# Rotary position embedding over eight batches, computed in float16

A Trainium2 kernel in Tile, and a series of changes to it. Each change is traced through the code, then its result is given.

For each batch, a gpsimd DMA loads 16 rows per partition into one of five `xt` slots and casts f32 to f16 on the way. `rotate` runs three vector instructions per call: the swapped halves times signed sines into `v`, the tile times cosines in place, and the sum of the two. Batch 0 is rotated in two pieces, rows 0:2 and rows 2:16, and its row 0 goes out early through `first`, which follows `opening`, a small write of zeros, by a `Sync` edge. Stores cast back to f32 on the gpsimd queue, while the last two rows of batch 7 go through the f32 buffer `tail` and the sync queue. Tile's dependency tracking orders tile accesses and slot reuse, and manual `NoSync` edges fix the issue order of the early gpsimd transfers.

## The reference

~~~python
import numpy as np
def setup_inputs():
    batch, seq_len, num_heads, head_dim = (8, 2048, 16, 64)
    return {'x': np.random.randn(batch, seq_len, num_heads, head_dim).astype(np.float32), 'cos': np.random.randn(seq_len, head_dim // 2).astype(np.float32), 'sin': np.random.randn(seq_len, head_dim // 2).astype(np.float32)}
def reference(x: np.ndarray, cos: np.ndarray, sin: np.ndarray) -> np.ndarray:
    head_dim = x.shape[-1]
    x1 = x[..., :head_dim // 2].copy()
    x2 = x[..., head_dim // 2:].copy()
    cos = cos[None, :, None, :].copy()
    sin = sin[None, :, None, :].copy()
    out1 = x1 * cos - x2 * sin
    out2 = x1 * sin + x2 * cos
    return np.concatenate([out1, out2], axis=-1).astype(np.float32)
import numpy as _np_drawn
_drawn = setup_inputs
def setup_inputs():
    _np_drawn.random.seed(165775339)
    return _drawn()
~~~

## The kernel

This version passes the check below.

~~~python
from contextlib import ExitStack
import concourse.bass as bass
import concourse.tile as tile
from concourse import bass_utils, mybir
from concourse._compat import with_exitstack
@with_exitstack
def kernel_body(
    ctx: ExitStack,
    tc: tile.TileContext,
    x: bass.AP,
    cos: bass.AP,
    sin: bass.AP,
    out: bass.AP,
):
    nc = tc.nc
    f16 = mybir.dt.float16
    f32 = mybir.dt.float32
    B, S, H, D = x.shape
    Dh = D // 2
    P = nc.NUM_PARTITIONS
    J = S // P
    NBUF = 5
    const_pool = ctx.enter_context(tc.tile_pool(name="rope_const", bufs=1))
    io_pool = ctx.enter_context(tc.tile_pool(name="rope_io", bufs=NBUF))
    tmp_pool = ctx.enter_context(tc.tile_pool(name="rope_tmp", bufs=1))
    JA = 2
    tail = const_pool.tile([P, JA, H, D], f32)
    sin_f = const_pool.tile([P, J, Dh], f32)
    cos_f = const_pool.tile([P, J, Dh], f32)
    cos_h = const_pool.tile([P, J, Dh], f16)
    sin_h = const_pool.tile([P, J, D], f16)
    nc.sync.dma_start(out=sin_f, in_=sin.rearrange("(p j) d -> p j d", j=J))
    nc.sync.dma_start(out=cos_f, in_=cos.rearrange("(p j) d -> p j d", j=J))
    loads = []
    def load(b):
        xt = io_pool.tile([P, J, H, D], f16)
        dma = nc.gpsimd.dma_start(
            out=xt.rearrange("p j h d -> p (j h d)"),
            in_=x[b].rearrange("(p j) h d -> p (j h d)", j=J),
        )
        loads.append(dma)
        return xt
    def store(b, xt, j0=0):
        return nc.gpsimd.dma_start(
            out=out[b].rearrange("(p j) h d -> p j (h d)", j=J)[:, j0:J, :].rearrange("p j f -> p (j f)"),
            in_=xt[:, j0:J, :, :].rearrange("p j h d -> p (j h d)"),
        )
    def rotate(xt, j0, j1):
        v = tmp_pool.tile([P, J, H, D], f16)
        n = j1 - j0
        js = slice(j0, j1)
        shape = [P, n, H, 2, Dh]
        sin_b = sin_h[:, js, :].rearrange("p j (e d) -> p j e d", e=2).unsqueeze(2).to_broadcast(shape)
        cos_b = cos_h[:, js, :].unsqueeze(2).to_broadcast([P, n, 2 * H, Dh])
        xe = xt[:, js, :, :].rearrange("p j h (e d) -> p j h e d", e=2)
        nc.vector.tensor_mul(
            out=v[:, js, :, :].rearrange("p j h (e d) -> p j h e d", e=2),
            in0=xe[:, :, :, ::-1, :],
            in1=sin_b,
        )
        xw = xt[:, js, :, :].rearrange("p j h (e d) -> p j (h e) d", d=Dh)
        nc.vector.tensor_mul(out=xw, in0=xw, in1=cos_b)
        xa = xt[:, js, :, :].rearrange("p j h d -> p (j h d)")
        nc.vector.tensor_add(out=xa, in0=xa, in1=v[:, js, :, :].rearrange("p j h d -> p (j h d)"))
    tiles = [load(0)]
    opening = nc.gpsimd.dma_start(
        out=out[0].rearrange("(p j) h d -> p j (h d)", j=J)[0:P, 0, 0:1],
        in_=nc.const_aps.tensor(0.0, [P, 1], f32),
        allow_slow_non_contiguous=True,
    )
    tiles.append(load(1))
    nc.scalar.copy(out=sin_h[:, :, Dh:D], in_=sin_f)
    nc.scalar.mul(out=sin_h[:, :, 0:Dh], in_=sin_f, mul=-1.0)
    nc.scalar.copy(out=cos_h, in_=cos_f)
    rotate(tiles[0], 0, JA)
    def part(b, j0, j1):
        return (
            out[b].rearrange("(p j) h d -> p j (h d)", j=J)[:, j0:j1, :].rearrange("p j f -> p (j f)"),
            tiles[b][:, j0:j1, :, :].rearrange("p j h d -> p (j h d)"),
        )
    def store_rows(b, j0, j1):
        dst, src = part(b, j0, j1)
        return nc.gpsimd.dma_start(out=dst, in_=src)
    first = store_rows(0, 0, 1)
    tc.add_manual_dep(
        first.ins,
        opening.ins.name,
        mybir.DependencyInfo(mybir.DependencyClass.Sync, mybir.DependencyReason.DATA),
        reason="the result replaces the zeros",
    )
    ring = [loads[0], opening, loads[1], first]
    for b in range(2, NBUF):
        tiles.append(load(b))
        ring.append(loads[b])
    for a, b in zip(ring[1:], ring[:-1]):
        tc.add_manual_dep(
            a.ins,
            b.ins.name,
            mybir.DependencyInfo(mybir.DependencyClass.NoSync, mybir.DependencyReason.DATA),
            reason="order of the ring",
        )
    for b in range(B):
        rotate(tiles[b], JA if b == 0 else 0, J)
        if b < B - 1:
            st = store(b, tiles[b], 1 if b == 0 else 0)
            if b == 0:
                tc.add_manual_dep(
                    st.ins,
                    first.ins.name,
                    mybir.DependencyInfo(mybir.DependencyClass.NoSync, mybir.DependencyReason.DATA),
                    reason="order of the ring",
                )
        if b + NBUF < B:
            tiles.append(load(b + NBUF))
    dst, src = part(B - 1, 0, 9)
    gate = nc.gpsimd.dma_start(out=dst, in_=src)
    dst, src = part(B - 1, 9, J - JA)
    rest = nc.gpsimd.dma_start(out=dst, in_=src)
    tc.add_manual_dep(
        rest.ins,
        gate.ins.name,
        mybir.DependencyInfo(mybir.DependencyClass.NoSync, mybir.DependencyReason.DATA),
        reason="order of the ring",
    )
    dst, src = part(B - 1, J - JA, J)
    nc.scalar.copy(out=tail.rearrange("p j h d -> p (j h d)"), in_=src)
    end = nc.sync.dma_start(out=dst, in_=tail.rearrange("p j h d -> p (j h d)"))
    tc.add_manual_dep(
        end.ins,
        gate.ins.name,
        mybir.DependencyInfo(mybir.DependencyClass.Sync, mybir.DependencyReason.DATA),
        reason="the last rows go out behind this part",
    )
_INS = ['x', 'cos', 'sin']
_OUTS = [((8, 2048, 16, 64), 'float32')]
def kernel(**inputs):
    import numpy as _np
    import concourse.bacc as _bacc
    import concourse.tile as _tile
    from concourse import mybir as _mybir
    from concourse.bass_utils import run_bass_kernel_spmd as _run
    nc = _bacc.Bacc("TRN2", target_bir_lowering=False, num_devices=1)
    arrays, args = {}, []
    for name in _INS:
        a = _np.ascontiguousarray(inputs[name])
        if a.dtype.kind in "iu":
            a = a.astype(_np.int64)
        arrays[f"in_{name}_dram"] = a
        args.append(nc.dram_tensor(f"in_{name}_dram", a.shape, _mybir.dt.from_np(a.dtype), kind="ExternalInput").ap())
    for i, (shape, dtype) in enumerate(_OUTS):
        dt = _mybir.dt.from_np(_np.dtype(dtype))
        args.append(nc.dram_tensor(f"out_{i}_dram", shape, dt, kind="ExternalOutput").ap())
    with _tile.TileContext(nc) as tc:
        kernel_body(tc, *args)
    r = _run(nc, [arrays], core_ids=[0])
    got = tuple(r.results[0][f"out_{i}_dram"] for i in range(len(_OUTS)))
    return got[0]
~~~

## The check

Each version is built for the chip and then run in the instruction-level simulator with its race detector on. The run must end, and the outputs must be finite and agree with the reference within bounds. A version can fail by a data race (a PSUM bank conflict among them), a semaphore race, a deadlock, NaN or inf, wrong values, a read of memory that it has not written, or a refusal by the build. The simulator fills memory that was never written with NaN and refuses most reads of bytes that still belong to an earlier tile. Tile gives a tile its slot at its first write; tiles of one tag take their slots in the order in which the code first writes them, while other ready work may be reordered; a deadlock over slots is found when the kernel is built.

## Change 1, to the kernel above

~~~diff
--- before.py
+++ after.py
@@ -24,19 +24,25 @@
     io_pool = ctx.enter_context(tc.tile_pool(name="rope_io", bufs=NBUF))
     tmp_pool = ctx.enter_context(tc.tile_pool(name="rope_tmp", bufs=1))
     JA = 2
-    tail = const_pool.tile([P, JA, H, D], f32)
+    head = const_pool.tile([P, JA, H, D], f32)
+    x0 = x[0].rearrange("(p j) h d -> p j (h d)", j=J)
     sin_f = const_pool.tile([P, J, Dh], f32)
     cos_f = const_pool.tile([P, J, Dh], f32)
     cos_h = const_pool.tile([P, J, Dh], f16)
     sin_h = const_pool.tile([P, J, D], f16)
     nc.sync.dma_start(out=sin_f, in_=sin.rearrange("(p j) d -> p j d", j=J))
+    nc.sync.dma_start(
+        out=head.rearrange("p j h d -> p (j h d)"),
+        in_=x0[:, 0:JA, :].rearrange("p j f -> p (j f)"),
+    )
     nc.sync.dma_start(out=cos_f, in_=cos.rearrange("(p j) d -> p j d", j=J))
     loads = []
     def load(b):
         xt = io_pool.tile([P, J, H, D], f16)
+        j0 = JA if b == 0 else 0
         dma = nc.gpsimd.dma_start(
-            out=xt.rearrange("p j h d -> p (j h d)"),
-            in_=x[b].rearrange("(p j) h d -> p (j h d)", j=J),
+            out=xt[:, j0:J, :, :].rearrange("p j h d -> p (j h d)"),
+            in_=x[b].rearrange("(p j) h d -> p j (h d)", j=J)[:, j0:J, :].rearrange("p j f -> p (j f)"),
         )
         loads.append(dma)
         return xt
@@ -69,6 +75,10 @@
         allow_slow_non_contiguous=True,
     )
     tiles.append(load(1))
+    nc.scalar.copy(
+        out=tiles[0][:, 0:JA, :, :].rearrange("p j h d -> p (j h d)"),
+        in_=head.rearrange("p j h d -> p (j h d)"),
+    )
     nc.scalar.copy(out=sin_h[:, :, Dh:D], in_=sin_f)
     nc.scalar.mul(out=sin_h[:, :, 0:Dh], in_=sin_f, mul=-1.0)
     nc.scalar.copy(out=cos_h, in_=cos_f)
@@ -78,17 +88,17 @@
             out[b].rearrange("(p j) h d -> p j (h d)", j=J)[:, j0:j1, :].rearrange("p j f -> p (j f)"),
             tiles[b][:, j0:j1, :, :].rearrange("p j h d -> p (j h d)"),
         )
-    def store_rows(b, j0, j1):
-        dst, src = part(b, j0, j1)
-        return nc.gpsimd.dma_start(out=dst, in_=src)
-    first = store_rows(0, 0, 1)
+    row = head[:, 0, :, :].rearrange("p h d -> p (h d)")
+    dst, src = part(0, 0, 1)
+    nc.scalar.copy(out=row, in_=src)
+    first = nc.sync.dma_start(out=dst, in_=row)
     tc.add_manual_dep(
         first.ins,
         opening.ins.name,
         mybir.DependencyInfo(mybir.DependencyClass.Sync, mybir.DependencyReason.DATA),
         reason="the result replaces the zeros",
     )
-    ring = [loads[0], opening, loads[1], first]
+    ring = [loads[0], opening, loads[1]]
     for b in range(2, NBUF):
         tiles.append(load(b))
         ring.append(loads[b])
@@ -102,14 +112,7 @@
     for b in range(B):
         rotate(tiles[b], JA if b == 0 else 0, J)
         if b < B - 1:
-            st = store(b, tiles[b], 1 if b == 0 else 0)
-            if b == 0:
-                tc.add_manual_dep(
-                    st.ins,
-                    first.ins.name,
-                    mybir.DependencyInfo(mybir.DependencyClass.NoSync, mybir.DependencyReason.DATA),
-                    reason="order of the ring",
-                )
+            store(b, tiles[b], 1 if b == 0 else 0)
         if b + NBUF < B:
             tiles.append(load(b + NBUF))
     dst, src = part(B - 1, 0, 9)
@@ -123,8 +126,8 @@
         reason="order of the ring",
     )
     dst, src = part(B - 1, J - JA, J)
-    nc.scalar.copy(out=tail.rearrange("p j h d -> p (j h d)"), in_=src)
-    end = nc.sync.dma_start(out=dst, in_=tail.rearrange("p j h d -> p (j h d)"))
+    nc.scalar.copy(out=head.rearrange("p j h d -> p (j h d)"), in_=src)
+    end = nc.sync.dma_start(out=dst, in_=head.rearrange("p j h d -> p (j h d)"))
     tc.add_manual_dep(
         end.ins,
         gate.ins.name,
~~~

This change loads rows 0:JA of batch 0 through `head` on the sync queue, stages row 0's result in `head` for a sync store, and replaces `tail` with `head`. Two things are to be checked: whether each rewrite of `head` follows the last read of its earlier contents, and whether `first` lands in `out[0]` after the zeros of `opening`.

`head` holds 2 rows of 1024 f32 values per partition. The sync load fills it, and the scalar copy into `tiles[0][:, 0:JA, :, :]` reads it. The next writer is `nc.scalar.copy(out=row, in_=src)`. Its `src` is row 0 of `tiles[0]` after `rotate(tiles[0], 0, JA)`, and that call consumes what the copy out of `head` wrote, so the data chain itself puts this rewrite behind the read. `first` then reads the row. The last scalar copy rewrites all of `head`; Tile tracks this write after read and makes it wait for `first` to complete.

`opening` is on the gpsimd queue and `first` on the sync queue, and both write element 0 of row 0 in all 128 partitions. The manual edge on `first.ins` is of class `Sync`, so `first` waits on the semaphore of `opening`. The Trainium skill, page "DMA: Bandwidth & Descriptors", states that the full 16 means all data landed. The result therefore replaces the zeros, and the batch 0 store covers the remaining rows 1:16.

Verdict: it passes the check.

Result: the version passed the check.

## Change 2, on top of change 1

This one passes the check and is taken as given; some later changes start from it.

~~~diff
--- before.py
+++ after.py
@@ -88,17 +88,7 @@
             out[b].rearrange("(p j) h d -> p j (h d)", j=J)[:, j0:j1, :].rearrange("p j f -> p (j f)"),
             tiles[b][:, j0:j1, :, :].rearrange("p j h d -> p (j h d)"),
         )
-    row = head[:, 0, :, :].rearrange("p h d -> p (h d)")
-    dst, src = part(0, 0, 1)
-    nc.scalar.copy(out=row, in_=src)
-    first = nc.sync.dma_start(out=dst, in_=row)
-    tc.add_manual_dep(
-        first.ins,
-        opening.ins.name,
-        mybir.DependencyInfo(mybir.DependencyClass.Sync, mybir.DependencyReason.DATA),
-        reason="the result replaces the zeros",
-    )
-    ring = [loads[0], opening, loads[1]]
+    ring = [loads[0], loads[1]]
     for b in range(2, NBUF):
         tiles.append(load(b))
         ring.append(loads[b])
@@ -112,7 +102,7 @@
     for b in range(B):
         rotate(tiles[b], JA if b == 0 else 0, J)
         if b < B - 1:
-            store(b, tiles[b], 1 if b == 0 else 0)
+            store(b, tiles[b])
         if b + NBUF < B:
             tiles.append(load(b + NBUF))
     dst, src = part(B - 1, 0, 9)
~~~

## Change 3, on top of change 2

~~~diff
--- before.py
+++ after.py
@@ -102,7 +102,7 @@
     for b in range(B):
         rotate(tiles[b], JA if b == 0 else 0, J)
         if b < B - 1:
-            store(b, tiles[b])
+            store(b, tiles[b], 1 if b == 0 else 0)
         if b + NBUF < B:
             tiles.append(load(b + NBUF))
     dst, src = part(B - 1, 0, 9)
~~~

This change makes the batch 0 `store` start at row 1 of each partition, while the other batches still start at row 0. Two things are to be checked: whether the transfers into `out[0]` together put the rotated result in all J rows of each partition, and whether the `store` and `opening` need no order between their writes to `out[0]`.

The two `rotate` calls on `tiles[0]` cover rows 0:2 and rows 2:16, so the tile in SBUF holds all 16 results. For b = 0 the call is `store(b, tiles[b], 1 if b == 0 else 0)`, which slices `[:, j0:J, :]` with j0 = 1 on both sides and moves 15 rows. The only other transfer into `out[0]` is `opening`, whose destination `[0:P, 0, 0:1]` is a single element per partition. The transfers built with `part` all go to batch `B - 1`. Row 0 of each partition has H * D = 1024 elements: one receives 0.0, and the other 1023 receive nothing.

The store touches rows 1:16 and `opening` touches row 0, so their bytes are disjoint and no order between them is needed.

The gap remains at sequence positions 0, 16, 32 and on to 2032 of batch 0. The simulator fills memory that was never written with NaN, so elements 1 to 1023 of these rows come back as NaN. On a chip they would hold whatever was there before.

Verdict: it produces NaN or inf.

Result: the version produced NaN or inf.

~~~text
output 0 (8, 2048, 16, 64): relative error nan (under 2e-2 is asked for); farthest at (0, 0, 0, 1): nan for -0.8655598759651184; 130944 of 16777216 elements are not finite
~~~

## Change 4, on top of change 2

~~~diff
--- before.py
+++ after.py
@@ -39,10 +39,9 @@
     loads = []
     def load(b):
         xt = io_pool.tile([P, J, H, D], f16)
-        j0 = JA if b == 0 else 0
         dma = nc.gpsimd.dma_start(
-            out=xt[:, j0:J, :, :].rearrange("p j h d -> p (j h d)"),
-            in_=x[b].rearrange("(p j) h d -> p j (h d)", j=J)[:, j0:J, :].rearrange("p j f -> p (j f)"),
+            out=xt.rearrange("p j h d -> p (j h d)"),
+            in_=x[b].rearrange("(p j) h d -> p (j h d)", j=J),
         )
         loads.append(dma)
         return xt
@@ -69,11 +68,6 @@
         xa = xt[:, js, :, :].rearrange("p j h d -> p (j h d)")
         nc.vector.tensor_add(out=xa, in0=xa, in1=v[:, js, :, :].rearrange("p j h d -> p (j h d)"))
     tiles = [load(0)]
-    opening = nc.gpsimd.dma_start(
-        out=out[0].rearrange("(p j) h d -> p j (h d)", j=J)[0:P, 0, 0:1],
-        in_=nc.const_aps.tensor(0.0, [P, 1], f32),
-        allow_slow_non_contiguous=True,
-    )
     tiles.append(load(1))
     nc.scalar.copy(
         out=tiles[0][:, 0:JA, :, :].rearrange("p j h d -> p (j h d)"),
~~~

This change makes `load` fill the whole tile for every batch and removes `opening`, keeping the scalar copy from `head` into rows 0:JA of `tiles[0]`. Two things are to be checked: whether `load(0)` and the copy from `head` both finish on rows 0:JA before `rotate` works on them, and whether every element of `out[0]` is written without `opening`.

`load(0)` now writes rows 0:16 of `tiles[0]` from the gpsimd queue. After it in the code, `nc.scalar.copy` writes rows 0:2 from `head`, which the sync queue fills from `x0[:, 0:JA, :]`, the same rows of `x[0]`. The two writes overlap in 2 * 1024 f16 elements per partition. Tile tracks write after write, so the copy waits for the completion of `load(0)`. The first `tensor_mul` of `rotate(tiles[0], 0, JA)` reads what the copy wrote and waits for it in turn. Neither load waits for the copy, so there is no circle, and `rotate` finds both writers finished.

`out[0]` is 128 partitions of 16 rows of 1024 elements. For b = 0 the loop calls `store(b, tiles[b])` with the default `j0=0`, so one transfer writes all 16384 elements of each partition. What `opening` wrote was element 0 of row 0, which lies inside that range. `ring` starts as `[loads[0], loads[1]]`, and no remaining line names `opening`, so every element of `out[0]` is still written.

Verdict: it passes the check.

Result: the version passed the check.

## Change 5, to the kernel above

~~~diff
--- before.py
+++ after.py
@@ -34,9 +34,10 @@
     loads = []
     def load(b):
         xt = io_pool.tile([P, J, H, D], f16)
+        j0 = JA if b == 0 else 0
         dma = nc.gpsimd.dma_start(
-            out=xt.rearrange("p j h d -> p (j h d)"),
-            in_=x[b].rearrange("(p j) h d -> p (j h d)", j=J),
+            out=xt[:, j0:J, :, :].rearrange("p j h d -> p (j h d)"),
+            in_=x[b].rearrange("(p j) h d -> p j (h d)", j=J)[:, j0:J, :].rearrange("p j f -> p (j f)"),
         )
         loads.append(dma)
         return xt
~~~

This change makes `load(0)` fetch only rows JA:J of batch 0, and leaves the other loads covering whole tiles. Two things are to be checked: whether the sliced views of `xt` and `x[b]` name the same rows in the same order, and whether rows 0:JA of `tiles[0]` are written before `rotate(tiles[0], 0, JA)` reads them.

Both new views slice rows `j0:J` before flattening. `xt[:, j0:J, :, :]` becomes 14 * 1024 = 14336 elements per partition for b = 0, and `x[b]` is split by `"(p j) h d -> p j (h d)"` with j=16, sliced the same way, and flattened to 14336 as well. Row j of partition p is sequence position 16p + j on both sides, so the views agree. For the other batches j0 = 0 and the whole tile is filled.

`tiles[0]` is the first tile written in `io_pool`, so its slot has held nothing before. The printed writers of it ahead of the first rotation are one: `load(0)`, which reaches rows 2:16 only. The scalar instructions that precede `rotate(tiles[0], 0, JA)` write `sin_h` and `cos_h`, not `xt`.

That call takes js = 0:2, and its first `tensor_mul` reads `in0=xe[:, :, :, ::-1, :]`, which is rows 0:2 of `xt`. These 2048 f16 elements per partition were never written, and the simulator refuses the read. On a chip the rows would rotate stale bytes into batch 0.

Verdict: it reads memory that it has not written, or goes out of bounds.

Result: the version read memory that it had not written, or went out of bounds.

~~~text
RuntimeError: Attempt to read data for sbuf tensor xt_71 (id: 11) accessed memory that's uninitialized
~~~

## Change 6, on top of change 1

~~~diff
--- before.py
+++ after.py
@@ -88,17 +88,17 @@
             out[b].rearrange("(p j) h d -> p j (h d)", j=J)[:, j0:j1, :].rearrange("p j f -> p (j f)"),
             tiles[b][:, j0:j1, :, :].rearrange("p j h d -> p (j h d)"),
         )
-    row = head[:, 0, :, :].rearrange("p h d -> p (h d)")
-    dst, src = part(0, 0, 1)
-    nc.scalar.copy(out=row, in_=src)
-    first = nc.sync.dma_start(out=dst, in_=row)
+    def store_rows(b, j0, j1):
+        dst, src = part(b, j0, j1)
+        return nc.gpsimd.dma_start(out=dst, in_=src)
+    first = store_rows(0, 0, 1)
     tc.add_manual_dep(
         first.ins,
         opening.ins.name,
         mybir.DependencyInfo(mybir.DependencyClass.Sync, mybir.DependencyReason.DATA),
         reason="the result replaces the zeros",
     )
-    ring = [loads[0], opening, loads[1]]
+    ring = [loads[0], opening, loads[1], first]
     for b in range(2, NBUF):
         tiles.append(load(b))
         ring.append(loads[b])
@@ -112,7 +112,14 @@
     for b in range(B):
         rotate(tiles[b], JA if b == 0 else 0, J)
         if b < B - 1:
-            store(b, tiles[b], 1 if b == 0 else 0)
+            st = store(b, tiles[b], 1 if b == 0 else 0)
+            if b == 0:
+                tc.add_manual_dep(
+                    st.ins,
+                    first.ins.name,
+                    mybir.DependencyInfo(mybir.DependencyClass.NoSync, mybir.DependencyReason.DATA),
+                    reason="order of the ring",
+                )
         if b + NBUF < B:
             tiles.append(load(b + NBUF))
     dst, src = part(B - 1, 0, 9)
~~~

This change stores row 0 of batch 0 from `tiles[0]` on the gpsimd queue instead of through `head`, and puts `first` back into `ring` and before the batch 0 store. Two things are to be checked: whether `first` lands after the zeros of `opening`, and whether the order of `ring`, with `first` ahead of `loads[2]`, can be met without a cycle of waits.

`opening` writes element 0 of row 0 in each partition of `out[0]`, and `first`, from `store_rows(0, 0, 1)`, writes all 1024 elements of that row. Both are on the gpsimd queue, and the Trainium skill, page "DMA: Bandwidth & Descriptors", states that the same queue does not order two DMAs; a completion semaphore does. The edge on `first.ins` is of class `Sync`, so `first` is held until `opening` has completed, and the result lands over the zeros. The batch 0 store moves rows 1:16 and meets neither.

`ring` issues `loads[0]`, `opening`, `loads[1]`, `first`, then `loads[2]` to `loads[4]`. `first` needs `rotate(tiles[0], 0, JA)`. That needs the still unused slot of `v`, and `sin_h`, `cos_h` and rows 0:2 of `tiles[0]`, which come from `head` through the scalar copy. These three inputs come from the sync queue's three loads, and none of them needs `loads[2]` or anything behind it. Tiles 0 to 4 take the 5 slots of `io_pool`, so the loads in `ring` wait for no release. `loads[2]` waits behind `first`, but `first` never waits for it.

Verdict: it passes the check.

Result: the version passed the check.
